# A change to a kernel

A Trainium2 kernel in Tile for eight cores. Each change is traced through the code before it is run; then its result is given, and at the end why.

## The inputs

From the reference program:

~~~python
D_MODEL = 1024
BATCH = 1
SEQ = 2048
DEPTH = 1
POOL_WIDTH = D_MODEL
POOL_GROUPS = 4
POOL_GROUP_WIDTH = POOL_WIDTH // POOL_GROUPS
POOL_WINDOWS = (2, 4, 8, 16)
GLA_HEADS = 4
GLA_KEY_WIDTH = D_MODEL // 2
GLA_VALUE_WIDTH = D_MODEL
GLA_HEAD_K = GLA_KEY_WIDTH // GLA_HEADS
GLA_HEAD_V = GLA_VALUE_WIDTH // GLA_HEADS
GLA_GATE_RANK = 16
GLA_GATE_NORMALIZER = 16.0
GLA_CHUNK = 64
N_BRANCHES = 2
RMS_EPS = 1e-6
IN_SPLITS = (POOL_WIDTH, POOL_WIDTH, GLA_KEY_WIDTH, GLA_KEY_WIDTH, GLA_VALUE_WIDTH, GLA_VALUE_WIDTH, GLA_GATE_RANK, GLA_GATE_RANK, D_MODEL, D_MODEL)
IN_WIDTH = sum(IN_SPLITS)
kernel_name = "hybrid_pool_gla_gated_block"
_drawn_inputs = setup_float32
def setup_float32(seed: int = 0) -> dict:
    key = jax.random.key(0)
    ks = jax.random.split(key, 20)
    def nrm(k, shape, scale):
        return jax.random.normal(k, shape, jnp.float32) * scale
    L = DEPTH
    return {
        "x": nrm(ks[0], (BATCH, SEQ, D_MODEL), 1.0),
        "c": nrm(ks[1], (BATCH, D_MODEL), 1.0),
        "w_ada": nrm(ks[2], (L, D_MODEL, 3 * D_MODEL), 0.5 * D_MODEL ** -0.5),
        "b_ada": nrm(ks[3], (L, 3 * D_MODEL), 0.02),
        "g_pre": 1.0 + nrm(ks[4], (L, D_MODEL), 0.02),
        "g_post": 1.0 + nrm(ks[5], (L, D_MODEL), 0.02),
        "w_in": nrm(ks[6], (L, D_MODEL, IN_WIDTH), D_MODEL ** -0.5),
        "pool_w": nrm(ks[7], (L, POOL_GROUPS, POOL_GROUP_WIDTH, POOL_GROUP_WIDTH), POOL_GROUP_WIDTH ** -0.5),
        "pool_scale": 1.0 + nrm(ks[8], (L, POOL_WIDTH), 0.02),
        "gk_up_fwd": nrm(ks[9], (L, GLA_GATE_RANK, GLA_KEY_WIDTH), GLA_GATE_RANK ** -0.5),
        "gk_bias_fwd": nrm(ks[10], (L, GLA_KEY_WIDTH), 0.02),
        "gk_up_bwd": nrm(ks[11], (L, GLA_GATE_RANK, GLA_KEY_WIDTH), GLA_GATE_RANK ** -0.5),
        "gk_bias_bwd": nrm(ks[12], (L, GLA_KEY_WIDTH), 0.02),
        "gla_norm_g": 1.0 + nrm(ks[13], (L, GLA_HEAD_V), 0.02),
        "w_proj_pool": nrm(ks[14], (L, POOL_WIDTH, D_MODEL), POOL_WIDTH ** -0.5),
        "w_proj_gla": nrm(ks[15], (L, GLA_VALUE_WIDTH, D_MODEL), GLA_VALUE_WIDTH ** -0.5),
        "w_out": nrm(ks[16], (L, D_MODEL, D_MODEL), D_MODEL ** -0.5),
    }
def setup_float32(seed=0):
    import zlib
    import numpy as np
    out = dict(_drawn_inputs(seed))
    spreads = {}
    factors = {'g_pre': 5.643,
     'g_post': 22.443,
     'pool_scale': 26.478,
     'gk_bias_fwd': 64.0,
     'gk_bias_bwd': 64.0,
     'gla_norm_g': 64.0}
    for name, (base, spread) in spreads.items():
        noise = np.random.default_rng([zlib.crc32(name.encode()), seed]).standard_normal(out[name].shape)
        drawn = base * np.exp(spread * noise) if base else spread * noise
        out[name] = jnp.asarray(drawn.astype(out[name].dtype))
    for name, factor in factors.items():
        out[name] = (out[name] * factor).astype(out[name].dtype)
    return out
def setup_inputs():
    return {k: jnp.asarray(v).astype(jnp.bfloat16) for k, v in setup_float32(0).items()}
~~~

## The kernel

This version passes the check below.

~~~python
import numpy as np
import concourse.bass as bass
from concourse import mybir
from concourse.libnrt import ArmIdentity
from concourse.kernels.custom_comms.operand import get_peer_info
F32 = mybir.dt.float32
BF = mybir.dt.bfloat16
U8 = mybir.dt.uint8
ALU = mybir.AluOpType
AF = mybir.ActivationFunctionType
ET = mybir.EngineType
GROUPS = [list(range(8))]
D = 1024
KT = 8
T = 256
WINDOWS = (2, 4, 8, 16)
O_PIN, O_PG, O_Q, O_K, O_V, O_GG, O_LF, O_LB, O_BP, O_BG = 0, 1024, 2048, 2560, 3072, 4096, 5120, 5136, 5152, 6176
PIECES = ((0, 0, 128), (1, 0, 64), (1, 64, 64))
GROUPED = (((1, 2, 4), (3, 5), (6, 7)), ((1,), (4, 5), (2, 6), (3, 7)), ((1,), (4,), (2, 5), (3, 6), (7,)))
SEM_OF = tuple({q: 4 * i + j for j, qs in enumerate(g) for q in qs} for i, g in enumerate(GROUPED))
LO, HI, ALL = slice(0, 512), slice(512, 1024), slice(0, 1024)
def sent_columns(i, q):
    return (LO, HI) if i == 2 else (ALL,)
HT_ORDER = (0, 2, 3, 1, 6, 4, 7, 5)
SYNC = mybir.DependencyInfo(mybir.DependencyClass.Sync, mybir.DependencyReason.DATA)
def input_shard_spec():
    eight = ("core_a", "core_b", "hbm")
    return {"x": (None, eight, None), "c": (None, eight), "w_ada": (None, eight, None)}
def _edge_tables():
    tab = np.zeros((8, 4 * 16 + 16), dtype=np.float32)
    for r in range(8):
        for g, w in enumerate(WINDOWS):
            for e in range(16):
                pos = r * T + (e if e < 8 else T - 16 + e)
                cnt = min(pos + w // 2, 8 * T) - max(pos - w // 2, 0)
                tab[r, g * 16 + e] = w / cnt
        if r > 0:
            tab[r, 64 + r - 1] = 1.0
        if r < 7:
            tab[r, 72 + r + 1] = 1.0
    return tab
def kernel(tc, ins, outs):
    nc = tc.nc
    PE, ACT, DVE, POOL, SP = nc.tensor, nc.scalar, nc.vector, nc.gpsimd, nc.sync
    out = outs[0][0] if len(outs[0].shape) == 3 else outs[0][:, :]
    x = ins["x"][0]
    w_in = ins["w_in"][0].rearrange("(k p) n -> p k n", p=128)
    edge_dram = nc.inline_tensor(_edge_tables(), name="edge_tab")
    from contextlib import ExitStack
    es = ExitStack()
    with es:
        const = es.enter_context(tc.sbuf_pool(name="const", bufs=1))
        wpool = es.enter_context(tc.sbuf_pool(name="wpool", bufs=9))
        work = es.enter_context(tc.sbuf_pool(name="work", bufs=1))
        tmp = es.enter_context(tc.sbuf_pool(name="tmp", bufs=2))
        psum = es.enter_context(tc.psum_pool(name="psum", bufs=1))
        es.enter_context(tc.manual_schedule())
        def mm_ps(shape, dt=F32, name="mm"):
            return psum.tile(shape, dt, tag="mm", bufs=6, name=name)
        def aux_ps(shape, dt=F32, name="aux"):
            return psum.tile(shape, dt, tag="aux", bufs=2, name=name)
        ACT.preload_act_table_set("natural_log_exp_and_others")
        xt = const.tile([128, 2, D], BF, name="xt")
        SP.dma_start(out=xt[:, 0, :], in_=x[0:128, :])
        stage_c = const.tile([1, 128], BF, name="stage_c")
        SP.dma_start(out=stage_c[:], in_=ins["c"][:, :])
        SP.dma_start(out=xt[:, 1, :], in_=x[128:256, :])
        wada = work.tile([128, 3 * D], BF, tag="wada", name="wada")
        bada = const.tile([24, 128], BF, name="bada")
        def load_ada(c):
            return SP.dma_start(out=wada[:, c * D:(c + 1) * D], in_=ins["w_ada"][0][:, c * D:(c + 1) * D])
        stage = const.tile([18, 128], BF, name="stage")
        SP.dma_start(out=stage[0:8, :], in_=ins["g_pre"][0].rearrange("(r f) -> r f", f=128))
        load_ada(0)
        SP.dma_start(out=bada[:], in_=ins["b_ada"][0].rearrange("(j p) -> j p", p=128))
        load_ada(1)
        ones = const.tile([128, 128], BF, name="ones")
        DVE.memset(ones[:], 1.0)
        warm = const.tile([128, 512], BF, name="warm")
        DVE.memset(warm[:], 0.5)
        ident = const.tile([128, 128], BF, name="ident")
        POOL.affine_select(ident[:], ones[:], pattern=[[-1, 128]], compare_op=ALU.is_equal, fill=0.0, base=0, channel_multiplier=1)
        eighth = const.tile([24, 24], BF, name="eighth")
        DVE.tensor_scalar_mul(eighth[:], ident[0:24, 0:24], 0.125)
        epsc = const.tile([128, 1], F32, name="epsc")
        DVE.memset(epsc[:], 1e-6)
        ss = const.tile([128, 5], F32, name="ss")
        rstd = const.tile([128, 3], F32, name="rstd")
        pair = const.tile([128, 128], F32, name="pair")
        pair_b = const.tile([128, 128], BF, name="pair_b")
        mean_w = const.tile([128, 128], BF, name="mean_w")
        DVE.memset(mean_w[:], 1.0 / 256.0)
        wlr = const.tile([128, KT, 32], BF, name="wlr")
        lr = const.tile([128, 2, 128], BF, name="lr")
        DVE.memset(lr[:], 1.0)
        lrT = const.tile([128, T], BF, name="lrT")
        gup = const.tile([128, 256], BF, name="gup")
        SP.dma_start(out=wlr[:], in_=w_in[:, :, O_LF:O_LF + 32])
        def load(key, c0, t=None):
            t = wpool.tile([128, KT, 256], BF, tag="w", name=f"{key}{c0}") if t is None else t
            return t, SP.dma_start(out=t[:] , in_=ins[key][0].rearrange("(k p) n -> p k n", p=128)[:, :, c0:c0 + 256])
        def loads(key, c0, n):
            return [load(key, c0 + 256 * i)[0] for i in range(n)]
        wk = [wpool.tile([128, KT, 256], BF, tag="w", name="wk0")]
        def load_wk0(half):
            return SP.dma_start(out=wk[0][:, 4 * half:4 * half + 4], in_=w_in[:, 4 * half:4 * half + 4, O_K:O_K + 256])
        load_ada(2)
        load_wk0(0)
        def gate_weights(d, what, n, row):
            for i in range(2):
                r0 = 64 * i + 32 * d + row
                SP.dma_start(out=gup[r0:r0 + n, :], in_=what[:, 256 * i:256 * i + 256])
        def gate_bias(d):
            gate_weights(d, ins[("gk_bias_fwd", "gk_bias_bwd")[d]], 1, 16)
        gate_weights(0, ins["gk_up_fwd"][0], 16, 0)
        gate_weights(1, ins["gk_up_bwd"][0], 16, 0)
        wps = mm_ps([128, 512], name="wps")
        def spin(n, cols=512):
            for _ in range(n):
                PE.matmul(wps[:, 0:cols], lhsT=ones[:], rhs=warm[:, 0:cols], start=True, stop=True)
        xT = [mm_ps([128, 2, T], name=f"xT{j}") for j in range(4)]
        xn = work.tile([128, KT, T], BF, tag="asT", name="xn")
        diag = const.tile([128, 2, 128], BF, name="diag")
        junk = work.tile([128, 512], BF, name="junk")
        junk2 = work.tile([128, D], BF, tag="y1", name="junk2")
        def x_squares(m):
            ACT.activation(junk[:, 0:512], xt[:, m, 0:512], AF.Square, accum_out=ss[:, 2 * m:2 * m + 1])
            DVE.scalar_tensor_tensor(junk2[:, 0:512], xt[:, m, 512:1024], 1.0, xt[:, m, 512:1024], op0=ALU.mult, op1=ALU.mult, accum_out=ss[:, 2 * m + 1:2 * m + 2])
        def x_transpose(m):
            for k in range(KT):
                PE.matmul(xT[k // 2][:, k % 2, m * 128:(m + 1) * 128], lhsT=xt[:, m, k * 128:(k + 1) * 128], rhs=diag[:, m, :], start=True, stop=True)
        ada = const.tile([128, 8, 16], F32, name="ada")
        seg = work.tile([128, 16, 65], F32, tag="p1", name="seg")
        g16 = [work.tile([128, 2, 16, 65], F32, tag=f"g16{d}", name=f"g16{d}") for d in range(2)]
        la = [g[:, 0] for g in g16]
        cum = [g[:, 1] for g in g16]
        tri_f = tmp.tile([128, 4, 128], BF, tag="tm1", bufs=5, name="tri_f")
        tri = const.tile([128, 4, 128], U8, name="tri")
        with tc.collective(replica_groups=GROUPS, shared_outs=[ada[:]], sems=1) as cc:
            POOL.memset(seg[:], 1.0)
            POOL.memset(seg[:, :, 0:1], 0.0)
            POOL.memset(la[0][:, :, 64:65], 0.0)
            POOL.memset(la[1][:, :, 0:1], 0.0)
            POOL.memset(tri_f[:], 1.0)
            POOL.affine_select(tri_f[:], tri_f[:], pattern=[[0, 4], [1, 128]], compare_op=ALU.is_ge, fill=0.0, base=0, channel_multiplier=-1)
            POOL.tensor_copy(tri[:], tri_f[:])
            for c in range(2):
                POOL.tensor_add(pair_b[:, 64 * c:64 * c + 64], ident[:, 0:64], ident[:, 64:128])
                POOL.tensor_copy(pair[:, 64 * c:64 * c + 64], ident[:, 0:64])
                POOL.tensor_add(pair[:, 64 * c:64 * c + 64], pair[:, 64 * c:64 * c + 64], ident[:, 64:128])
            spin(4)
            cps = aux_ps([128, 1], name="cps")
            PE.matmul(cps[:], lhsT=stage_c[:], rhs=ones[0:1, 0:1], start=True, stop=True)
            spin(3)
            x_squares(0)
            ce = const.tile([128, 1], F32, name="ce")
            ACT.activation(ce[:], cps[:], AF.Exp, scale=-1.0)
            x_squares(1)
            DVE.tensor_scalar_add(ce[:], ce[:], 1.0)
            both = ss[:, 0:4].rearrange("p (m e) -> p e m", e=2)
            DVE.tensor_add(rstd[:, 0:2], both[:, 0], both[:, 1])
            DVE.reciprocal(ce[:], ce[:])
            ACT.activation(rstd[:, 0:2], rstd[:, 0:2], AF.Ln, scale=1.0 / D, bias=epsc[:])
            ACT.activation(rstd[:, 0:2], rstd[:, 0:2], AF.Exp, scale=-0.5)
            sc = const.tile([128, 1], BF, name="sc")
            DVE.tensor_mul(sc[:], ce[:], cps[:])
            adaps = mm_ps([128, 24], name="adaps")
            def ada_columns(ps, j0, n):
                PE.matmul(ps, lhsT=bada[:], rhs=eighth[:, j0:j0 + n], start=True, stop=False)
                for j in range(n):
                    PE.matmul(ps[:, j:j + 1], lhsT=wada[:, (j0 + j) * 128:(j0 + j + 1) * 128], rhs=sc[:], start=False, stop=(j == n - 1))
            cols = const.tile([128, 18], F32, name="cols")
            def x_diag(m):
                return DVE.tensor_scalar_mul(diag[:, m, :], ident[:], rstd[:, m:m + 1])
            stps = aux_ps([128, 8], BF, name="stps")
            PE.transpose(stps[:], stage[0:8, :], ident[0:8, 0:8])
            DVE.tensor_copy(cols[:, 0:8], stps[:])
            spin(1)
            ada_columns(adaps[:, 0:16], 0, 16)
            x_diag(0)
            x_transpose(0)
            diagonals = x_diag(1)
            x_transpose(1)
            ada_mine = const.tile([128, 16], F32, name="ada_mine")
            DVE.tensor_copy(ada_mine[:, 0:8], adaps[:, 0:8])
            DVE.scalar_tensor_tensor(ada_mine[:, 8:16], adaps[:, 8:16], 0.125, cols[:, 0:8], op0=ALU.add, op1=ALU.mult)
            (recv,) = cc.sems
            inc = cc.remote_dma_broadcast_einops(ada[:], ada_mine[:], remote_sem=recv, repeat="R p f -> S p R f")
            cc.wait_inc(recv, inc, acquire=[ada[:]])
        DVE.tensor_copy(xn[:, 0:2, :], xT[0][:])
        for k in (3, 7):
            ACT.copy(xn[:, k, :], xT[k // 2][:, 1, :])
        spin(2)
        ada_columns(adaps[:, 16:24], 16, 8)
        spin(1)
        ada_sum = const.tile([128, 16], F32, name="ada_sum")
        DVE.tensor_reduce(ada_sum[:], ada[:].rearrange("p r c -> p c r"), axis=mybir.AxisListType.X, op=ALU.add)
        shift, gs = ada_sum[:, 0:8], ada_sum[:, 8:16]
        hT = [const.tile([128, T], BF, name=f"hT{k}") for k in range(KT)]
        ends = const.tile([128, 136], F32, name="ends")
        for k in HT_ORDER:
            if k == 6:
                ACT.copy(ends[:, 128:136], adaps[:, 16:24])
            src = xn[:, k, :] if k in (0, 1, 3, 7) else xT[k // 2][:, k % 2, :]
            if k in (2, 6):
                ACT.activation(hT[k][:], src, AF.Identity, bias=shift[:, k:k + 1], scale=gs[:, k:k + 1])
            else:
                eng = POOL if k in (3, 7) else DVE
                eng.tensor_scalar(hT[k][:], src, gs[:, k:k + 1], shift[:, k:k + 1], op0=ALU.mult, op1=ALU.add)
        def own(k):
            return hT[k][:]
        def proj_pair(w, name):
            ps = mm_ps([128, 2, T], name=name)
            for i in range(2):
                for k in range(KT):
                    PE.matmul(ps[:, i, :], lhsT=w[:, k, i * 128:(i + 1) * 128], rhs=own(k), start=(k == 0), stop=(k == KT - 1))
            return ps
        dma = load_wk0(1)
        tc.add_manual_dep(dma.ins, diagonals.ins.name, SYNC, reason="the ada exchange goes first")
        wk += loads("w_in", O_K + 256, 1)
        gate_bias(0)
        gate_bias(1)
        wpin = loads("w_in", O_PIN, 4)
        wv = loads("w_in", O_V, 4)
        edge = const.tile([128, 80], F32, name="edge")
        SP.dma_start(out=edge[:], in_=edge_dram[bass.ds(SP.partition_id(), 1), :].to_broadcast([128, 80]))
        SP.dma_start(out=stage[8:16, :], in_=ins["pool_scale"][0].rearrange("(r f) -> r f", f=128))
        SP.dma_start(out=stage[16:18, :], in_=ins["gla_norm_g"][0].rearrange("(r f) -> r f", f=128))
        wq = loads("w_in", O_Q, 2)
        ada_dram = nc.dram_tensor("gate_row", [1, D], F32)
        gg = const.tile([128, D], F32, name="gg")
        lrps = [aux_ps([128, 32], name=f"lrps{m}") for m in range(2)]
        kps0 = [mm_ps([128, T], name=f"kps0{i}") for i in range(2)]
        for k in HT_ORDER:
            first, last = k == HT_ORDER[0], k == HT_ORDER[-1]
            for m in range(2):
                PE.matmul(lrps[m][:], lhsT=hT[k][:, m * 128:(m + 1) * 128], rhs=wlr[:, k, :], start=first, stop=last)
            PE.matmul(kps0[0][:], lhsT=wk[0][:, k, 0:128], rhs=own(k), start=first, stop=last)
        for m in range(2):
            ACT.copy(lr[:, m, :].rearrange("p (i d c) -> p i d c", i=2, d=2)[:, :, :, 0:16],
                     lrps[m][:].rearrange("p (d c) -> p d c", d=2).unsqueeze(1).to_broadcast([128, 2, 2, 16]))
        kT = work.tile([128, 4, T], BF, tag="ke", bufs=1, name="kT")
        qT = work.tile([128, 4, T], BF, name="qT")
        def gate_logits():
            z = [[mm_ps([128, 2, T], name=f"z{d}{i}") for i in range(2)] for d in range(2)]
            for j in range(2):
                for d in range(2):
                    for i in range(2):
                        rows = slice(64 * i + 32 * d, 64 * i + 32 * d + 17)
                        PE.matmul(z[d][i][:, j, :], lhsT=gup[rows, j * 128:(j + 1) * 128], rhs=lrT[rows, :], start=True, stop=True)
            return [[t[:].rearrange("p a b -> p (a b)") for t in zd] for zd in z]
        az1 = work.tile([128, 2, 512], F32, tag="p12", name="az1")
        def log_decay(d, zs):
            azs = [tmp.tile([128, 512], F32, tag="az", name="az") if d == 0 else az1[:, i] for i in range(2)]
            for az, z in zip(azs, zs):
                ACT.activation(az[:], z, AF.Abs)
            for az in azs:
                ACT.activation(az[:], az[:], AF.Exp, scale=-1.0)
            for az in azs:
                ACT.activation(az[:], az[:], AF.Ln, bias=1.0)
            for i, (az, z) in enumerate(zip(azs, zs)):
                z3, az3 = z.rearrange("p (c t) -> p c t", t=64), az[:].rearrange("p (c t) -> p c t", t=64)
                DVE.scalar_tensor_tensor(la[d][:, 8 * i:8 * i + 8, d:d + 64], z3, 0.0, az3, op0=ALU.min, op1=ALU.subtract)
        Dc = const.tile([128, 2, 4, 4], F32, name="Dc")
        fA = const.tile([128, 2, 4, 2], F32, name="fA")
        fB = const.tile([128, 2, 4, 2], F32, name="fB")
        D12 = const.tile([128, 2, 4], F32, name="D12")
        tot = const.tile([128, 2, 4], F32, name="tot")
        ebig = [l[:, :, 0:64] for l in la]
        esml = [c[:, :, 0:64] for c in cum]
        def scan(d):
            DVE.tensor_tensor_scan(cum[d].rearrange("p a b -> p (a b)"), seg[:].rearrange("p a b -> p (a b)"),
                                   la[d].rearrange("p a b -> p (a b)"), 0.0, op0=ALU.mult, op1=ALU.add)
        def recentre(d):
            halves = cum[d].rearrange("p (g e) t -> p g e t", e=2)
            POOL.tensor_tensor(halves[:, :, 0, 0:64], halves[:, :, 0, 0:64], halves[:, :, 0, 64:65].to_broadcast([128, 8, 64]), op=ALU.subtract)
        def exps(d):
            ACT.activation(Dc[:, d].rearrange("p h c -> p (h c)"), cum[d][:, :, 64], AF.Exp, scale=1.0 / 16)
            ACT.activation(ebig[d], cum[d][:, :, 0:64], AF.Exp, scale=-1.0 / 16)
            ACT.activation(esml[d], cum[d][:, :, 0:64], AF.Exp, scale=1.0 / 16)
        def factors(d, eng):
            eng.tensor_mul(D12[:, d], Dc[:, d, :, 1], Dc[:, d, :, 2])
            eng.tensor_copy(fA[:, d, :, 1], Dc[:, d, :, 3])
            eng.tensor_mul(fA[:, d, :, 0], D12[:, d], Dc[:, d, :, 3])
            eng.tensor_copy(fB[:, d, :, 0], Dc[:, d, :, 0])
            eng.tensor_mul(fB[:, d, :, 1], D12[:, d], Dc[:, d, :, 0])
            eng.tensor_mul(tot[:, d], fB[:, d, :, 1], Dc[:, d, :, 3])
        def big(name):
            return work.tile([128, 4, T], BF, name=name)
        def c16(t):
            return t[:].rearrange("p h (c t) -> p (h c) t", c=4)
        def g8(t):
            return t[:].rearrange("p h (m t) -> p (h m) t", m=2)
        def core_scale(eng, dst, src, f):
            eng.tensor_tensor(g8(dst), g8(src), f.rearrange("p h m -> p (h m)").unsqueeze(2).to_broadcast([128, 8, 128]), op=ALU.mult)
        A = [big(f"A{d}") for d in range(2)]
        B = [big(f"B{d}") for d in range(2)]
        A256 = [big(f"A256{d}") for d in range(2)]
        B256 = [big(f"B256{d}") for d in range(2)]
        Ae = [work.tile([128, 4, 128], BF, name=f"Ae{d}") for d in range(2)]
        Bs = [work.tile([128, 4, 128], BF, name=f"Bs{d}") for d in range(2)]
        def project_k(ps, w, i):
            for k in range(KT):
                PE.matmul(ps, lhsT=w[:, k, i * 128:(i + 1) * 128], rhs=own(k), start=(k == 0), stop=(k == KT - 1))
        project_k(kps0[1][:], wk[0], 1)
        for i in range(2):
            DVE.tensor_copy(kT[:, i, :], kps0[i][:])
        lrtp = aux_ps([128, T], BF, name="lrtp")
        for m in range(2):
            PE.transpose(lrtp[:, m * 128:(m + 1) * 128], lr[:, m, :], ident[:])
        ACT.copy(lrT[:], lrtp[:])
        kps1 = mm_ps([128, 2, T], name="kps1")
        project_k(kps1[:, 0, :], wk[1], 0)
        zs = gate_logits()
        project_k(kps1[:, 1, :], wk[1], 1)
        DVE.tensor_copy(kT[:, 2:4, :], kps1[:])
        log_decay(0, zs[0])
        scan(0)
        recentre(0)
        log_decay(1, zs[1])
        scan(1)
        rec = const.tile([128, 8, 260], BF, name="rec")
        S = const.tile([128, 8, 256], BF, name="S")
        near = work.tile([128, 8, 136], F32, name="near")
        states = es.enter_context(ExitStack())
        cc = states.enter_context(tc.collective(replica_groups=GROUPS, shared_outs=[near[:], rec[:], S[:]], sems=3))
        U = work.tile([128, 8, T + 16], F32, name="U")
        for g in range(4):
            ps = proj_pair(wpin[g], f"pin{g}")
            ACT.copy(U[:, 2 * g:2 * g + 2, 8:8 + T], ps[:])
            if g == 2:
                exps(0)
        recentre(1)
        for e, lo in ((0, 8), (1, T)):
            POOL.tensor_copy(ends[:, 64 * e:64 * e + 64].rearrange("p (c t) -> p c t", t=8), U[:, :, lo:lo + 8])
        inc = cc.remote_dma_broadcast_einops(near[:], ends[:], remote_sem=cc.sems[2], repeat="R p f -> S p R f")
        cc.wait_inc(cc.sems[2], inc, acquire=[near[:]])
        exps(1)
        def halo(eng, tag, side, lo):
            pick = tmp.tile([128, 8, 64], F32, tag=tag, bufs=1, name="pick")
            eng.tensor_tensor(pick[:], near[:, :, 64 - 64 * side:128 - 64 * side], edge[:, 64 + 8 * side:72 + 8 * side].unsqueeze(2).to_broadcast([128, 8, 64]), op=ALU.mult)
            eng.tensor_add(pick[:, 0:4], pick[:, 0:4], pick[:, 4:8])
            eng.tensor_add(pick[:, 0:2], pick[:, 0:2], pick[:, 2:4])
            p8 = pick[:].rearrange("p r (c t) -> p r c t", t=8)
            eng.tensor_add(U[:, :, lo:lo + 8], p8[:, 0], p8[:, 1])
        halo(POOL, "wsp", 0, 0)
        gate = const.tile([128, 4, 8], F32, name="gate")
        POOL.tensor_add(gate[:], near[:, 0:4, 128:136], near[:, 4:8, 128:136])
        POOL.tensor_add(gate[:, 0:2], gate[:, 0:2], gate[:, 2:4])
        POOL.tensor_add(gate[:, 0], gate[:, 0], gate[:, 1])
        POOL.dma_start(out=ada_dram[0].rearrange("(j p) -> p j", p=128), in_=gate[:, 0])
        factors(0, DVE)
        DVE.tensor_mul(c16(A[0]), c16(kT), ebig[0])
        core_scale(DVE, A256[0], A[0], fA[:, 0])
        factors(1, DVE)
        DVE.tensor_mul(c16(B[1]), c16(kT), esml[1])
        core_scale(DVE, B256[1], B[1], fB[:, 1])
        v = [const.tile([128, D], BF, name=f"v{m}") for m in range(2)]
        vps = {}
        def project_v(i, m, cs=(0, 1)):
            if 0 in cs:
                vps[i, m] = mm_ps([128, 512], name=f"vps{m}{i}")
            ps = vps[i, m]
            for c in cs:
                for k in range(KT):
                    PE.matmul(ps[:, c * 256:(c + 1) * 256], lhsT=hT[k][:, m * 128:(m + 1) * 128], rhs=wv[2 * i + c][:, k, :], start=(k == 0), stop=(k == KT - 1))
            if 1 in cs:
                ACT.copy(v[m][:, i * 512:(i + 1) * 512], ps[:])
        project_v(0, 0)
        project_v(0, 1)
        project_v(1, 0)
        stps = aux_ps([128, 18], BF, name="stps2")
        PE.transpose(stps[:], stage[:], ident[0:18, 0:18])
        DVE.tensor_copy(cols[:, 8:18], stps[:, 8:18])
        pay = const.tile([128, 8, 260], BF, name="pay")
        dec = pay[:, :, 256:260].rearrange("p (h x) e -> p h x e", x=2)
        st = const.tile([128, 8, 256], BF, name="st")
        POOL.memset(st[:, 0, 0:128], 0.0)
        POOL.memset(st[:, 7, 128:256], 0.0)
        def project_q(i):
            ps = proj_pair(wq[i], f"qps{i}")
            ACT.mul(qT[:, 2 * i:2 * i + 2, :], ps[:], 128.0 ** -0.5)
        def end_state(d):
            src = A256[0] if d == 0 else B256[1]
            tps = aux_ps([128, 8, 128], BF, name=f"ktps{d}")
            for h in range(4):
                for m in range(2):
                    PE.transpose(tps[:, h * 2 + m, :], src[:, h, m * 128:(m + 1) * 128], ident[:])
            ke = work.tile([128, 8, 128], BF, tag=("ke", "y0")[d], bufs=1, name=f"ke{d}")
            ACT.copy(ke[:], tps[:])
            return ke
        def end_kv(d, ke):
            for hp in range(2):
                ps = mm_ps([128, 2, 2, 128], name=f"kv{d}{hp}")
                for j in range(2):
                    h = hp * 2 + j
                    for m in range(2):
                        PE.matmul(ps[:, j].rearrange("p a b -> p (a b)"), lhsT=ke[:, h * 2 + m, :], rhs=v[m][:, h * 256:(h + 1) * 256], start=(m == 0), stop=(m == 1))
                DVE.tensor_copy(pay[:, hp * 4:hp * 4 + 4, d * 128:(d + 1) * 128], ps[:].rearrange("p a b c -> p (a b) c"))
        pooled = [const.tile([128, 2, T], BF, name=f"pooled{g}") for g in range(4)]
        def pool_group(g, eng):
            w, u = WINDOWS[g], U[:, 2 * g:2 * g + 2]
            n, step = T + 16, 1
            s = tmp.tile([128, 2, T + 16], F32, tag="wsp" if eng is POOL else "ws", bufs=1, name="ws")
            while step < w:
                n -= step
                src = u if step == 1 else s
                eng.tensor_add(s[:, :, 0:n], src[:, :, 0:n], src[:, :, step:step + n])
                step *= 2
            o = 8 - w // 2
            for e0, t0_ in ((0, 0), (8, T - 8)):
                eng.tensor_tensor(s[:, :, o + t0_:o + t0_ + 8], s[:, :, o + t0_:o + t0_ + 8],
                                  edge[:, g * 16 + e0:g * 16 + e0 + 8].unsqueeze(1).to_broadcast([128, 2, 8]), op=ALU.mult)
            def finish():
                DVE.scalar_tensor_tensor(pooled[g][:], s[:, :, o:o + T], 1.0 / w, u[:, :, 8:8 + T], op0=ALU.mult, op1=ALU.subtract)
            return finish
        for d in range(2):
            for xh_ in range(2):
                DVE.tensor_copy(dec[:, :, xh_, 2 * d], tot[:, d])
                DVE.tensor_sub(dec[:, :, xh_, 2 * d + 1], tot[:, d], dec[:, :, xh_, 2 * d])
        halo(DVE, "ws", 1, T + 8)
        ke0 = end_state(0)
        project_v(1, 1, (0,))
        ke1 = end_state(1)
        project_v(1, 1, (1,))
        pool_group(0, DVE)()
        end_kv(0, ke0)
        end_kv(1, ke1)
        inc = cc.remote_dma_broadcast_einops(rec[:], pay[:], remote_sem=cc.sems[0], rearrange="R P S F -> S P R F")
        cc.wait_inc(cc.sems[0], inc, acquire=[rec[:]])
        finish3 = pool_group(3, POOL)
        pool_group(1, DVE)()
        project_q(0)
        project_q(1)
        DVE.tensor_mul(c16(B[0]), c16(qT), esml[0])
        DVE.tensor_mul(c16(A[1]), c16(qT), ebig[1])
        pool_group(2, DVE)()
        finish3()
        wpg = loads("w_in", O_PG, 4)
        poolw = work.tile([128, 8, 256], BF, name="poolw")
        SP.dma_start(out=poolw[:], in_=ins["pool_w"][0].rearrange("g (k p) d -> p (g k) d", p=128))
        asT = work.tile([128, KT, T], BF, tag="asT", name="asT")
        def gated_pool(j):
            ps = proj_pair(wpg[j], f"pg{j}")
            spg = tmp.tile([128, 2, T], BF, tag="tm1", bufs=5, name="spg")
            ACT.activation(spg[:], ps[:], AF.Silu)
            return spg
        def gated_pool_out(j, spg):
            aps = mm_ps([128, 2, T], name=f"a{j}")
            for i in range(2):
                for k in range(2):
                    PE.matmul(aps[:, i, :], lhsT=poolw[:, j * 2 + k, i * 128:(i + 1) * 128], rhs=pooled[j][:, k, :], start=(k == 0), stop=(k == 1))
            for i in range(2):
                ct = j * 2 + i
                DVE.scalar_tensor_tensor(asT[:, ct, :], aps[:, i, :], cols[:, 8 + ct:9 + ct], spg[:, i, :], op0=ALU.mult, op1=ALU.mult)
        ACT.preload_act_table_set("silu_and_others")
        spg0 = gated_pool(0)
        spg1 = gated_pool(1)
        rdec = const.tile([128, 8, 2], F32, name="rdec")
        for d in range(2):
            DVE.tensor_add(rdec[:, :, d], rec[:, :, 256 + 2 * d], rec[:, :, 257 + 2 * d])
        curs = [None, None]
        for step in range(7):
            for d in range(2):
                a_, b_ = (step, step + 1) if d == 0 else (7 - step, 6 - step)
                nxt = work.tile([128, 128], F32, tag=f"S{d}", bufs=2, name=f"S{d}")
                kv = rec[:, a_, d * 128:(d + 1) * 128]
                if curs[d] is None:
                    DVE.tensor_copy(nxt[:], kv)
                else:
                    DVE.scalar_tensor_tensor(nxt[:], curs[d][:], rdec[:, a_, d:d + 1], kv, op0=ALU.mult, op1=ALU.add)
                POOL.tensor_copy(st[:, b_, d * 128:(d + 1) * 128], nxt[:])
                curs[d] = nxt
        inc = cc.remote_dma_broadcast_einops(S[:], st[:], remote_sem=cc.sems[1], rearrange="R P S F -> S P R F")
        cc.wait_inc(cc.sems[1], inc, acquire=[S[:]])
        core_scale(POOL, A256[1], A[1], fA[:, 1])
        core_scale(POOL, B256[0], B[0], fB[:, 0])
        def half_scale(eng, dst, src, lo, f):
            eng.tensor_tensor(dst[:], src[:, :, lo:lo + 128], f.unsqueeze(2).to_broadcast([128, 4, 128]), op=ALU.mult)
        for d in range(2):
            half_scale(POOL, Ae[d], A[d], 0, Dc[:, d, :, 1])
            half_scale(POOL, Bs[d], B[d], 128, Dc[:, d, :, 2])
        gated_pool_out(0, spg0)
        spg2 = gated_pool(2)
        gated_pool_out(1, spg1)
        spg3 = gated_pool(3)
        wgg = loads("w_in", O_GG, 4)
        wbp = loads("w_in", O_BP, 4)
        gpost = work.tile([128, D], BF, tag="ke", bufs=1, name="gpost")
        SP.dma_start(out=gpost[:], in_=ins["g_post"][:, :].to_broadcast([128, D]))
        SP.dma_start(out=gg[:], in_=ada_dram[:, :].to_broadcast([128, D]))
        wbg = loads("w_in", O_BG, 4)
        wpp = loads("w_proj_pool", 0, 4)
        wpgl = loads("w_proj_gla", 0, 4)
        wo = loads("w_out", 0, 1)
        spare = work.tile([128, 2, KT, 256], BF, tag="U", name="spare")
        for i, t in enumerate((work.tile([128, KT, 256], BF, tag="near", name="spare1"), spare[:, 0], spare[:, 1])):
            wo.append(load("w_out", 256 * (i + 1), t)[0])
        sg = const.tile([128, KT, T], BF, name="sg")
        tbp = work.tile([128, KT, T], BF, tag="wada", name="tbp")
        late = work.tile([128, 3, KT, T], BF, tag="p12", name="late")
        og, mg, tbg = late[:, 0], late[:, 1], late[:, 2]
        for j in range(4):
            ps = proj_pair(wgg[j], f"gg{j}")
            ACT.activation(sg[:, 2 * j:2 * j + 2, :], ps[:], AF.Silu)
            if j in (1, 2):
                gated_pool_out(1 + j, (spg2, spg3)[j - 1])
        for j in range(4):
            ps = proj_pair(wbp[j], f"bp{j}")
            ACT.activation(tbp[:, 2 * j:2 * j + 2, :], ps[:], AF.Tanh, scale=0.5)
        scT = [work.tile([128, 4, T], BF, tag=f"scT{m}", name=f"scT{m}") for m in range(2)]
        t0, t1 = slice(0, 128), slice(128, 256)
        for m, ts in enumerate((t0, t1)):
            fps = mm_ps([128, 4, 128], name=f"f{m}")
            bps = mm_ps([128, 4, 128], name=f"b{m}")
            for h in range(4):
                PE.matmul(bps[:, h, :], lhsT=B[1][:, h, ts], rhs=A[1][:, h, ts], start=True, stop=True)
            for h in range(4):
                PE.matmul(fps[:, h, :], lhsT=A[0][:, h, ts], rhs=B[0][:, h, ts], start=True, stop=True)
            ACT.copy(scT[m][:, :, ts], bps[:])
            DVE.copy_predicated(scT[m][:, :, ts], tri[:], fps[:])
        for m, ts, lh, rh in ((0, t1, Ae[0], Bs[0]), (1, t0, Bs[1], Ae[1])):
            ops_ = mm_ps([128, 4, 128], name=f"off{m}")
            for h in range(4):
                PE.matmul(ops_[:, h, :], lhsT=lh[:, h, :], rhs=rh[:, h, :], start=True, stop=True)
            ACT.copy(scT[m][:, :, ts], ops_[:])
        for j in range(4):
            ps = proj_pair(wbg[j], f"bg{j}")
            ACT.activation(tbg[:, 2 * j:2 * j + 2, :], ps[:], AF.Tanh, scale=0.5)
        POOL.tensor_scalar_mul(gpost[:], gpost[:], 0.5)
        POOL.tensor_mul(gg[:], gg[:], gpost[:])
        x2 = work.tile([64, 2, 512], BF, tag="A0", name="x2")
        gg2 = work.tile([128, 512], F32, tag="A1", name="gg2")
        for g, cs in enumerate((LO, HI)):
            rows = slice(64 * g, 64 * g + 64)
            POOL.tensor_copy(gg2[rows, :], gg[rows, cs])
            POOL.tensor_copy(x2[:, g, :], xt[rows, 1, LO])
        states.close()
        ev = [work.tile([128, 7, D], BF, tag=f"g16{m}", name=f"ev{m}") for m in range(2)]
        cc = es.enter_context(tc.collective(replica_groups=GROUPS, shared_outs=[e[:] for e in ev], sems=13))
        ACT.preload_act_table_set("natural_log_exp_and_others")
        ops_h, sqs = [None] * 4, [None] * 4
        def o_head(h):
            ps = mm_ps([128, 2, T], name=f"o{h}")
            for i in range(2):
                r = 2 * h + i
                for m in range(2):
                    PE.matmul(ps[:, i, :], lhsT=v[m][:, r * 128:(r + 1) * 128], rhs=scT[m][:, h, :], start=(m == 0), stop=False)
                PE.matmul(ps[:, i, :], lhsT=S[:, r, 0:128], rhs=B256[0][:, h, :], start=False, stop=False)
                PE.matmul(ps[:, i, :], lhsT=S[:, r, 128:256], rhs=A256[1][:, h, :], start=False, stop=True)
            sq = tmp.tile([128, 2, T], BF, tag="tm1", bufs=5, name="sq")
            ACT.activation(sq[:], ps[:], AF.Square)
            DVE.tensor_add(sq[:, 0, :], sq[:, 0, :], sq[:, 1, :])
            ops_h[h], sqs[h] = ps, sq
        def o_norm(h):
            ms = aux_ps([128, T], name=f"ms{h}")
            PE.matmul(ms[:], lhsT=mean_w[:], rhs=sqs[h][:, 0, :], start=True, stop=True)
            rs = tmp.tile([128, T], F32, tag="rs", name="rs")
            ACT.activation(rs[:], ms[:], AF.Ln, bias=epsc[:])
            ACT.activation(rs[:], rs[:], AF.Exp, scale=-0.5)
            t = tmp.tile([128, 2, T], BF, tag="tm1", bufs=5, name="og_t")
            for i in range(2):
                DVE.scalar_tensor_tensor(t[:, i, :], ops_h[h][:, i, :], cols[:, 16 + i:17 + i], rs[:], op0=ALU.mult, op1=ALU.mult)
            DVE.tensor_mul(og[:, 2 * h:2 * h + 2, :], t[:], sg[:, 2 * h:2 * h + 2, :])
        yp = work.tile([128, KT, T], BF, tag="p1", name="yp")
        def y_pool(j, t0_, n):
            ts = slice(t0_, t0_ + n)
            yps = mm_ps([128, 2, n], name=f"ypp{t0_}{j}")
            for i in range(2):
                for k in range(KT):
                    PE.matmul(yps[:, i, :], lhsT=wpp[j][:, k, i * 128:(i + 1) * 128], rhs=asT[:, k, ts], start=(k == 0), stop=(k == KT - 1))
            DVE.scalar_tensor_tensor(yp[:, 2 * j:2 * j + 2, ts], tbp[:, 2 * j:2 * j + 2, ts], 1.0, yps[:], op0=ALU.add, op1=ALU.mult)
        o_head(0)
        o_head(1)
        o_head(2)
        o_norm(0)
        o_head(3)
        o_norm(1)
        y_pool(0, 0, 128)
        o_norm(2)
        y_pool(1, 0, 128)
        o_norm(3)
        y_pool(2, 0, 128)
        y_pool(3, 0, 128)
        def y_gla(m, p0, n, half):
            ts, cs = slice(m * 128 + p0, m * 128 + p0 + n), slice(4 * half, 4 * half + 4)
            yps = mm_ps([128, 4, n], name=f"ygp{m}{p0}{half}")
            for i in range(4):
                w = wpgl[2 * half + i // 2]
                for k in range(KT):
                    PE.matmul(yps[:, i, :], lhsT=w[:, k, (i % 2) * 128:(i % 2 + 1) * 128], rhs=og[:, k, ts], start=(k == 0), stop=(k == KT - 1))
            def merge():
                t = tmp.tile([128, 4, n], BF, tag="tm1", bufs=5, name="yg_t")
                DVE.scalar_tensor_tensor(t[:], tbg[:, cs, ts], 1.0, yps[:], op0=ALU.add, op1=ALU.mult)
                DVE.tensor_add(mg[:, cs, ts], t[:], yp[:, cs, ts])
            return merge
        y = [work.tile([128, D], BF, tag=f"y{m}", name=f"y{m}") for m in range(2)]
        def out_tile(m):
            ssq = tmp.tile([128, 4], F32, tag="ssq", name="ssq")
            yt = work.tile([128, D], BF, tag="B0", name="yt")
            pss = [mm_ps([128, 256], name=f"out{m}{c}") for c in range(4)]
            for ks in ((0, 1, 2, 3), (4, 5, 6, 7)):
                for c in range(4):
                    for k in ks:
                        PE.matmul(pss[c][:], lhsT=mg[:, k, m * 128:(m + 1) * 128], rhs=wo[c][:, k, :], start=(k == 0), stop=(k == KT - 1))
            r = tmp.tile([128, 1], F32, tag="r", name="r")
            rb = tmp.tile([128, 1], F32, tag="rb", name="rb")
            last = aux_ps([128, 2], name=f"last{m}")
            for c in range(4):
                ACT.activation(junk[:, 0:256], pss[c][:], AF.Square, scale=0.5, accum_out=ssq[:, c:c + 1] if c < 3 else last[:, 0:1])
                if c == 3:
                    ACT.activation(last[:, 1:2], last[:, 0:1], AF.Ln, scale=1.0 / D, bias=rb[:])
                    ACT.activation(r[:], last[:, 1:2], AF.Exp, scale=-0.5)
                if c == 2:
                    DVE.tensor_reduce(rb[:], ssq[:, 0:3], axis=mybir.AxisListType.X, op=ALU.add)
                    DVE.tensor_scalar(rb[:], rb[:], 1.0 / D, 1e-6, op0=ALU.mult, op1=ALU.add)
                DVE.tensor_mul(yt[:, c * 256:(c + 1) * 256], pss[c][:], gg[:, c * 256:(c + 1) * 256])
            def finish():
                ACT.mul(yt[:, HI], yt[:, HI], r[:])
                DVE.scalar_tensor_tensor(y[0][:, LO], yt[:, LO], r[:], xt[:, 0, LO], op0=ALU.mult, op1=ALU.add)
                DVE.tensor_add(y[0][:, HI], yt[:, HI], xt[:, 0, HI])
            return finish
        def out_half(p0, before=lambda: None, last=False):
            ts = slice(128 + p0, 192 + p0)
            chunks = (slice(0, 256), slice(256, 384), slice(384, 512)) if last else (slice(0, 256), slice(256, 512))
            pss = [mm_ps([128, cs.stop - cs.start], name=f"out{p0}{c}") for c, cs in enumerate(chunks)]
            for ks in ((0, 1, 2, 3), (4, 5, 6, 7)):
                for c, cs in enumerate(chunks):
                    ws = slice(cs.start % 256, cs.start % 256 + cs.stop - cs.start)
                    for k in ks:
                        for g in range(2):
                            PE.matmul(pss[c][64 * g:64 * g + 64, :], lhsT=mg[:, k, ts], rhs=wo[2 * g + cs.start // 256][:, k, ws], start=(k == 0), stop=(k == KT - 1))
            before()
            sq2 = tmp.tile([128, 3], F32, tag="ssq", name="sq2")
            for c, cs in enumerate(chunks):
                ACT.activation(junk[:, 0:cs.stop - cs.start], pss[c][:], AF.Square, scale=0.5, accum_out=sq2[:, c:c + 1])
                DVE.tensor_mul(yts[:, p0 // 64, cs], pss[c][:], gg2[:, cs])
            parts = [(pair, sq2[:, c:c + 1]) for c in range(len(chunks))]
            if not last:
                hi = tmp.tile([128, 2], BF, tag="sqh", name="sqh")
                lo = tmp.tile([128, 2], BF, tag="sql", name="sql")
                DVE.tensor_copy(hi[:], sq2[:, 0:2])
                DVE.tensor_sub(lo[:], sq2[:, 0:2], hi[:])
                parts = [(pair_b, t[:, c:c + 1]) for c in range(2) for t in (hi, lo)]
            r = tmp.tile([128, 1], F32, tag="r", name="r")
            def row_sums():
                total = aux_ps([128, 1], name=f"sum{p0}")
                for i, (w, sq) in enumerate(parts):
                    for rows in (slice(0, 64), slice(64, 128)) if last else (slice(0, 128),):
                        PE.matmul(total[rows, :], lhsT=w[:, rows], rhs=sq, start=(i == 0), stop=(i == len(parts) - 1))
                ACT.activation(r[:], total[:], AF.Ln, scale=1.0 / D, bias=epsc[:])
                ACT.activation(r[:], r[:], AF.Exp, scale=-0.5)
            def finish(between=lambda: None):
                rows, low, high = slice(p0, p0 + 64), slice(0, 64), slice(64, 128)
                ACT.mul(y[1][rows, HI], yts[high, p0 // 64, :], r[high, :])
                DVE.scalar_tensor_tensor(y[1][rows, LO], yts[low, p0 // 64, :], r[low, :], x2[:, p0 // 64, :], op0=ALU.mult, op1=ALU.add)
                between()
                DVE.tensor_add(y[1][rows, HI], y[1][rows, HI], xt[rows, 1, HI])
            return row_sums, finish
        for j in range(3):
            y_pool(j, 128, 64)
        y_gla(0, 0, 128, 0)()
        y_gla(0, 0, 128, 1)()
        finish = out_tile(0)
        yts = work.tile([128, 2, 512], BF, tag="B1", name="yts")
        finish()
        y_pool(3, 128, 64)
        y_gla(1, 0, 64, 0)()
        y_gla(1, 0, 64, 1)()
        for j in range(2):
            y_pool(j, 192, 64)
        row_sums, finish = out_half(0)
        for j in range(2, 4):
            y_pool(j, 192, 64)
        row_sums()
        finish(y_gla(1, 64, 64, 0))
        y_gla(1, 64, 64, 1)()
        row_sums, finish = out_half(64, last=True)
        row_sums()
        finish()
        by_logical = {}
        for kk in range(128):
            a = ArmIdentity(kk, n=128)
            by_logical[a.logical] = a
        outv = out.rearrange("(r m p) d -> m p r d", r=8, m=2)
        for arm in tc.SwitchCoreId(engines=[ET.Pool, ET.SP], n=128):
            rank = arm.logical % 8
            first = arm.logical - rank
            if rank == 0:
                cc.wait_entry_barrier(synchronizes=[])
                def engines_of(q):
                    return get_peer_info(by_logical[first + q].pa, arm.pa).peer_dma_mask.bit_count()
                for i, (m, p0, n) in enumerate(PIECES):
                    ps_ = slice(p0, p0 + n)
                    (POOL if m else SP).dma_start(out=outv[m, ps_, 0, :], in_=y[m][ps_, :])
                    for qs in GROUPED[i]:
                        cc.wait_inc(cc.sems[SEM_OF[i][qs[0]]], sum(engines_of(q) * len(sent_columns(i, q)) for q in qs), acquire=[ev[m][ps_, q - 1, :] for q in qs])
                        for run in ((1,), (2, 4)) if qs == (1, 2, 4) else (qs,):
                            d = run[1] - run[0] if len(run) > 1 else 1
                            rows, slots = slice(run[0], run[-1] + 1, d), slice(run[0] - 1, run[-1], d)
                            (POOL if i == 2 and qs == (4,) else SP).dma_start(out=outv[m, ps_, rows, :], in_=ev[m][ps_, slots, :])
            else:
                to = get_peer_info(arm.pa, by_logical[first].pa)
                for i, (m, p0, n) in enumerate(PIECES):
                    ps_ = slice(p0, p0 + n)
                    for cs in sent_columns(i, rank):
                        cc.remote_dma(ev[m][ps_, rank - 1, cs], y[m][ps_, cs], remote_sem=cc.sems[SEM_OF[i][rank]], pid=to.peer_pid,
                                      routing_id=to.peer_routing_id, dma_engine_mask=to.peer_dma_mask)
~~~

## The check

Each version is built for the chip and then run in the instruction-level simulator with its race detector on. The run must end, and the outputs must be finite and agree with the reference within bounds. A version can fail by a data race, a semaphore race, a deadlock, NaN or inf, wrong values, a read of memory that it has not written, or a refusal by the build. The simulator fills memory that was never written with NaN and refuses most reads of bytes that still belong to an earlier tile. Tile gives a tile its slot at its first write; tiles of one tag take their slots in the order in which the code first writes them, while other ready work may be reordered; a deadlock over slots is found when the kernel is built. The race detector takes semaphore waits and drains, with what follows from them, as order. Queue order serves between TensorE's matmuls and transposes, except in the row-tile case below; on another engine it does not order a compute instruction's write after an earlier compute instruction's read, whatever the distance. It also counts as data races, when nothing orders them, two engines on one PSUM bank and 32-partition quadrant, reads included; two matmuls from different row tiles of one tiling mode into one bank and quadrant; and two Pool instructions in which different Q7 cores both read or both write the same 16 partitions, the cores being counted from each operand's start partition. A wait on an engine's compute instruction covers its earlier compute instructions. Most reads of SBUF or PSUM bytes last written under another tensor's name are refused, padding included.

## Change 1, to the kernel above

~~~diff
--- before.py
+++ after.py
@@ -632,10 +632,15 @@
                             PE.matmul(pss[c][64 * g:64 * g + 64, :], lhsT=mg[:, k, ts], rhs=wo[2 * g + cs.start // 256][:, k, ws], start=(k == 0), stop=(k == KT - 1))
             before()
             sq2 = tmp.tile([128, 3], F32, tag="ssq", name="sq2")
+            yl = tmp.tile([128, 2, 128], F32, tag="az", name="yl")
+            if last:
+                DVE.tensor_copy(yl[:, 0], pss[1][:])
+                DVE.scalar_tensor_tensor(yl[:, 1], yl[:, 0], 0.25, yl[:, 0], op0=ALU.mult, op1=ALU.mult, accum_out=sq2[:, 1:2])
             for c, cs in enumerate(chunks):
-                ACT.activation(junk[:, 0:cs.stop - cs.start], pss[c][:], AF.Square, scale=0.5, accum_out=sq2[:, c:c + 1])
-                DVE.tensor_mul(yts[:, p0 // 64, cs], pss[c][:], gg2[:, cs])
-            parts = [(pair, sq2[:, c:c + 1]) for c in range(len(chunks))]
+                if c != 1 or not last:
+                    ACT.activation(junk[:, 0:cs.stop - cs.start], pss[c][:], AF.Square, scale=0.5, accum_out=sq2[:, c:c + 1])
+                DVE.tensor_mul(yts[:, p0 // 64, cs], yl[:, 0] if c == 1 and last else pss[c][:], gg2[:, cs])
+            parts = [(pair, sq2[:, c:c + 1]) for c in ((1, 0, 2) if last else (0, 1))]
             if not last:
                 hi = tmp.tile([128, 2], BF, tag="sqh", name="sqh")
                 lo = tmp.tile([128, 2], BF, tag="sql", name="sql")
~~~

### Trace

1. The diff, hunk by hunk, all inside `out_half`.
 - New tile `yl`, [128, 2, 128] F32, pool `tmp`, tag `az`, created on both calls.
 - Under `last`, DVE copies `pss[1]` to `yl[:, 0]`, then squares it into `yl[:, 1]` with `accum_out=sq2[:, 1:2]`.
 - ACT's Square for c = 1 is skipped under `last`, and the DVE multiply for c = 1 reads `yl[:, 0]`.
 - `parts` becomes column order (1, 0, 2) under `last`, else (0, 1).

2. Space and slots of `az`. `yl` takes 2·128·4 = 1024 B per partition. The existing tiles of that tag are [128, 512] F32, 2048 B, from `log_decay(0)`, so the tag's maximum and its two slots do not grow. `log_decay(1)` uses `az1[:, i]`, not the tag. The two old tiles are last read by the DVE `scalar_tensor_tensor` into `la[0]`, far earlier on the same engine that first writes `yl`. The release comes before the need, so no slot cycle arises.

3. Could the unwritten `yl` of the first call do harm? For `out_half(0)`, `last` is False. `if c != 1 or not last` is always true, and `yl[:, 0] if c == 1 and last` always selects `pss[c][:]`. That tile has no accessor. A slot is given at first write, so it should take none; even if it took one, the tag has two slots, the old tiles are finished, and the second `yl` still fits. How the builder treats a tile without accessors is not printed; a small doubt stays.

4. Shapes for `last=True`. Chunks are 0:256, 256:384 and 384:512, so `pss[1]` is [128, 128] F32. `yl[:, 0]` is [128, 128], `gg2[:, 256:384]` is [128, 128], and the output `yts[:, 1, 256:384]` is [128, 128]. All agree.

5. Operand legality. The copy has one PSUM input and an SBUF output. The `scalar_tensor_tensor` has two SBUF inputs, both `yl[:, 0]`, starting at partition 0, and writes a disjoint half, `yl[:, 1]`. The multiply's inputs `yl` and `gg2` also both start at partition 0. The Trainium skill's VectorE page warns of a hang for two SBUF inputs in different quadrants; here the quadrants are equal.

6. Is the copy-then-square read ordered? That VectorE page also says the pipeline drain does not make a same-engine read-after-write safe, so a wait is needed. The instructions stand outside `tile_critical`, and Tile tracks the write of `yl[:, 0]` and emits the semaphore for the square and for the multiply. The first write of these bytes under the name `yl` is the copy itself, so neither read meets old or unwritten data.

7. Values. The accumulator adds (y·0.25)·y over 128 columns, equal to the removed Square with scale 0.5, (0.5y)². The op pair mult, mult with an F32 accumulator column has the form used in `x_squares`, whose target `ss` is likewise never preset. Column 1 of `sq2` therefore holds the same sum up to rounding.

8. Writers of `sq2` under `last`: DVE writes column 1; ACT writes columns 0 (c = 0) and 2 (c = 2). Bytes are disjoint. Is any column left unwritten before PE reads it? `parts` reads 1, 0, 2, and all three have a writer traced earlier. Tag `ssq` has two slots: `ssq` of `out_tile(0)`, `sq2` of the first half, then this one in the first one's slot, whose readers ended before. Its first write is now DVE's rather than ACT's, which changes only which engine waits.

9. PSUM banks. Each `mm` tile has its own bank. DVE's early copy of `pss[1]` can overlap ACT's Square on `pss[0]`, in another bank. PE finishes chunk 1 before chunk 2, whose bank differs again. On `pss[0]` and `pss[2]` ACT and DVE still both read, and Tile serializes a same-bank pair within a tensor. `pss[1]` now has only DVE as reader, so one pair disappears.

10. Accumulation into `total`. With i = 0, column 1 starts rows 0:64 and then rows 64:128; i = 1 and 2 add, and i = 2 stops. The PSUM page clears bits per bank and written quadrant: the first start touches quadrants 0–1, the second 2–3, so neither clears the other. The reorder changes only the order of addition. For the first half, `parts` is overwritten by the `hi`/`lo` list, so (0, 1) has no effect.

11. Waits around the removed ACT Square: its column's wait moves to DVE's accumulator write, and ACT's remaining squares of c = 0 and 2 stand. DVE waits for `pss[1]`, which PE completes without needing DVE's later work, so no cycle forms.

12. Forecast: a pass. The riskiest new access is PE's read of `sq2[:, 1:2]`, now written by DVE; the tracked dependency on `accum_out=sq2[:, 1:2]` closes it. The remaining doubt is the accessor-less `yl` of the first call.

Verdict before the run: it passes the check (chance of passing: 90 in 100).

### Result

The version passed the check.

## Why change 1 passed

A near version deadlocked:

~~~text
concourse.bass_interp.DeadlockException: Deadlock detected!
Tile y1_1408 (needed by I-1839, InstActivation from kernel.py::660) is waiting for a slot of tag 'y1' (without tag= or offset=, a tile's tag is its name) of pool 'work' (bufs=1); all of that tag's slots are held by junk2_161.
If the tiles on a line above must be live at the same time, raise bufs= for their tag or give some of them another tag.
Core 0, ins I-1842, InstTensorScalarPtr from kernel.py::594 deadlocked waiting for instruction I-1840, InstTensorScalarPtr from kernel.py::661 to start in instruction I-1842
[cut]
~~~

From that version to this one:

~~~diff
--- before.py
+++ after.py
@@ -633,12 +633,12 @@
             before()
             sq2 = tmp.tile([128, 3], F32, tag="ssq", name="sq2")
-            yl = tmp.tile([128, 128], F32, tag="az", name="yl")
+            yl = tmp.tile([128, 2, 128], F32, tag="az", name="yl")
             if last:
-                DVE.tensor_copy(yl[:], pss[1][:])
-                DVE.scalar_tensor_tensor(junk2[:, 0:128], yl[:], 0.25, yl[:], op0=ALU.mult, op1=ALU.mult, accum_out=sq2[:, 1:2])
+                DVE.tensor_copy(yl[:, 0], pss[1][:])
+                DVE.scalar_tensor_tensor(yl[:, 1], yl[:, 0], 0.25, yl[:, 0], op0=ALU.mult, op1=ALU.mult, accum_out=sq2[:, 1:2])
             for c, cs in enumerate(chunks):
                 if c != 1 or not last:
                     ACT.activation(junk[:, 0:cs.stop - cs.start], pss[c][:], AF.Square, scale=0.5, accum_out=sq2[:, c:c + 1])
-                DVE.tensor_mul(yts[:, p0 // 64, cs], yl[:] if c == 1 and last else pss[c][:], gg2[:, cs])
+                DVE.tensor_mul(yts[:, p0 // 64, cs], yl[:, 0] if c == 1 and last else pss[c][:], gg2[:, cs])
             parts = [(pair, sq2[:, c:c + 1]) for c in ((1, 0, 2) if last else (0, 1))]
             if not last:
~~~

The risky place is where the square's unused product goes. Here it is `yl[:, 1]`, in a tile of tag `az` (two slots). Its earlier tiles were last read in `log_decay(0)`, so a slot is free when `DVE.tensor_copy(yl[:, 0], pss[1][:])` first writes it.

The near version wrote `junk2[:, 0:128]` instead. `junk2` and `y[1]` both use tag `y1` of `work` (`bufs=1`). That late write kept `junk2` alive until `out_half(64, last=True)`, yet the earlier half's `finish` needs `y[1]`. The message says so: `y1_1408` waits for a slot "held by junk2_161". I-1840, likely the `y[1][rows, LO]` write, stands before I-1842, likely the merge passed as `between`. That merge feeds `mg`, which the second half's matmuls read before the square can run, so the cycle closes. In this version `junk2` is last used in `x_squares`.

The deciding rule comes from the message and the stated slot behaviour: tiles of one tag share its slots, and a slot is not free while an access to its old tile is outstanding.

On a chip. No chip run of this version is shown, and a pass in the simulator leaves that open.

The trace in hindsight. The forecast was right. Step 2 decided it: it found the `az` tag's two old tiles finished and no slot cycle. Step 1 had noted that the product goes to `yl[:, 1]`; no step weighed other scratch targets, and step 12 ranked the `sq2[:, 1:2]` read as riskiest, while the near run shows that the product's tile was the delicate choice. Recounted: 2·128·4 = 1024 B against 2048 B, and `parts` reads columns 1, 0, 2, each with one writer. Step 3 left open how the builder treats the accessor-less `yl` of the first call; the pass settles that it does no harm to this build.

To carry over. When an added instruction needs a scratch output late in a Tile kernel, check the tag and `bufs` of the tile it writes: reusing an old tile extends its life past the next tile of that tag and can close a cycle.
